# A change to a kernel

A Trainium2 kernel in Tile for eight cores. Each change is traced through the code before it is run; then its result is given, and at the end why.

## The inputs

From the reference program:

~~~python
D_MODEL = 1024
BATCH = 1
SEQ = 256
DEPTH = 2
HEAD_DIM = 64
N_ATTN_HEADS = 8
N_SGU_GROUPS = 8
ATTN_WIDTH = N_ATTN_HEADS * HEAD_DIM
SGU_WIDTH = N_SGU_GROUPS * HEAD_DIM
MIX_WIDTH = ATTN_WIDTH + SGU_WIDTH
IN_COLS = 3 * ATTN_WIDTH + N_ATTN_HEADS + 2 * SGU_WIDTH
Q_BLOCK = 128
CHUNK = 128
D_FF_DENSE = 2816
N_EXPERTS = 8
TOP_K = 2
D_FF_EXPERT = 3584
N_MOD = 6
EPS = 1e-6
N_DENSE = (DEPTH + 1) // 2
N_MOE = DEPTH // 2
kernel_name = "hybrid_fox_sgu_moe_block"
_drawn_inputs = setup_float32
def setup_float32(seed: int = 0) -> dict:
    key = jax.random.key(0)
    ks = jax.random.split(key, 24)
    f32 = jnp.float32
    D = D_MODEL
    def nrm(k, shape, scale):
        return jax.random.normal(k, shape, f32) * scale
    def gain(k, shape):
        return 1.0 + 0.02 * jax.random.normal(k, shape, f32)
    return {
        "x": jax.random.normal(ks[0], (BATCH, SEQ, D), f32),
        "c": jax.random.normal(ks[1], (BATCH, D), f32),
        "w_ada": nrm(ks[2], (DEPTH, D, N_MOD * D), 0.1 * D ** -0.5),
        "b_ada": nrm(ks[3], (DEPTH, N_MOD * D), 0.01),
        "g_pre_mix": gain(ks[4], (DEPTH, D)),
        "g_post_mix": gain(ks[5], (DEPTH, D)),
        "g_pre_ffn": gain(ks[6], (DEPTH, D)),
        "g_post_ffn": gain(ks[7], (DEPTH, D)),
        "w_in": nrm(ks[8], (DEPTH, D, IN_COLS), D ** -0.5),
        "b_forget": jax.random.uniform(ks[9], (DEPTH, N_ATTN_HEADS), f32, 1.0, 5.0),
        "g_v": gain(ks[10], (DEPTH, SGU_WIDTH)),
        "w_spatial": nrm(ks[11], (DEPTH, N_SGU_GROUPS, CHUNK, CHUNK), 0.5 * CHUNK ** -0.5),
        "b_spatial": 1.0 + nrm(ks[12], (DEPTH, N_SGU_GROUPS, CHUNK), 0.1),
        "g_out_attn": gain(ks[13], (DEPTH, ATTN_WIDTH)),
        "g_out_sgu": gain(ks[14], (DEPTH, SGU_WIDTH)),
        "w_out": nrm(ks[15], (DEPTH, MIX_WIDTH, D), MIX_WIDTH ** -0.5),
        "w_gate_up_dense": nrm(ks[16], (N_DENSE, D, 2 * D_FF_DENSE), D ** -0.5),
        "w_down_dense": nrm(ks[17], (N_DENSE, D_FF_DENSE, D), D_FF_DENSE ** -0.5),
        "w_router": nrm(ks[18], (N_MOE, D, N_EXPERTS), D ** -0.5),
        "w_gate_up_exp": nrm(ks[19], (N_MOE, N_EXPERTS, D, 2 * D_FF_EXPERT), D ** -0.5),
        "w_down_exp": nrm(ks[20], (N_MOE, N_EXPERTS, D_FF_EXPERT, D), D_FF_EXPERT ** -0.5),
    }
def setup_float32(seed=0):
    import zlib
    import numpy as np
    out = dict(_drawn_inputs(seed))
    spreads = {}
    factors = {'g_v': 2.96}
    for name, (base, spread) in spreads.items():
        noise = np.random.default_rng([zlib.crc32(name.encode()), seed]).standard_normal(out[name].shape)
        drawn = base * np.exp(spread * noise) if base else spread * noise
        out[name] = __import__('jax').numpy.asarray(drawn.astype(out[name].dtype))
    for name, factor in factors.items():
        out[name] = (out[name] * factor).astype(out[name].dtype)
    return out
def setup_inputs():
    return {k: jnp.asarray(v).astype(jnp.bfloat16) for k, v in setup_float32(0).items()}
~~~

## The kernel

This version passes the check below. Parts that the changes do not touch are left out, as marked.

~~~python
from concourse import mybir, bass
from concourse.masks import make_identity
A = ("core_a", "core_b", "hbm")
BF = mybir.dt.bfloat16
F16 = mybir.dt.float16
F32 = mybir.dt.float32
U32 = mybir.dt.uint32
ACT = mybir.ActivationFunctionType
OP = mybir.AluOpType
AX = mybir.AxisListType
EPS = 1e-6
RG = [list(range(8))]
LNEXP = "natural_log_exp_and_others"
GELU = "gelu_apprx_tanh_and_others"
SILU = "silu_and_others"
GC = 0.044715
GS = 2 * 0.7978845608028654
def input_shard_spec():
    return {
        "b_forget": (None, A),
        "g_v": (None, A),
        "w_spatial": (None, A, None, None),
        "b_spatial": (None, A, None),
        "g_out_attn": (None, A),
        "g_out_sgu": (None, A),
        "w_down_dense": (None, A, None),
        "w_gate_up_exp": (None, "core_a", None, None),
        "w_down_exp": (None, "core_a", ("core_b", "hbm"), None),
    }
def kernel(tc, ins, outs):
# ... lines 31 to 33 left out
    quarter = nc.sync.snap(pid % 4)
    vquad = nc.vector.snap(nc.vector.partition_id() // 4)
    with (
        tc.manual_schedule(engines={mybir.EngineType.Activation, mybir.EngineType.DVE, mybir.EngineType.PE, mybir.EngineType.Pool}),
        tc.sbuf_pool(name="const", bufs=1) as cp,
        tc.sbuf_pool(name="wk", bufs=1) as wk,
        tc.sbuf_pool(name="moe", bufs=2) as mp,
        tc.psum_pool(name="ps", bufs=7) as pp,
        tc.psum_pool(name="pw", bufs=1) as pw,
    ):
        def psum(shape, dt=F32):
            return pp.tile(shape, dt, name="ps", tag="ps")
        epst = cp.tile([128, 1], F32, name="epst")
        nc.vector.memset(epst[:], EPS)
        def table(name):
            nc.scalar.preload_act_table_set(name)
        def rsqrt(dst, src, scale):
            nc.scalar.activation(dst, src, ACT.Ln, scale=scale, bias=epst[:])
            nc.scalar.activation(dst, dst, ACT.Exp, scale=-0.5)
        queue = []
        def enqueue(dst, srcv):
            queue.append((dst, srcv))
        def release(n, after=None):
            for _ in range(n):
                if not queue:
                    return
                dst, srcv = queue.pop(0)
                if callable(dst):
                    dst = dst()
                d = nc.sync.dma_start(out=dst, in_=srcv)
                if after is not None:
                    tc.add_manual_dep(d.ins, after.ins.name,
                                      mybir.DependencyInfo(mybir.DependencyClass.Sync, mybir.DependencyReason.DATA))
        def warm(n, after=None):
            for i in range(n):
                mm = nc.tensor.matmul(wps[:], lhsT=wrm[:, 0:128], rhs=wrm[:], start=True, stop=True)
                if i == 0 and after is not None:
                    tc.add_manual_dep(mm.ins, after.ins.name,
                                      mybir.DependencyInfo(mybir.DependencyClass.Sync, mybir.DependencyReason.DATA))
        cstk = cp.tile([8, 128], BF, name="cstk")
        nc.sync.dma_start(out=cstk[:], in_=ins["c"].rearrange("o (k p) -> (o k) p", p=128))
        xnat = wk.tile([128, 2, 1024], BF, name="xnat", tag="xnat")
        nc.sync.dma_start(out=xnat[:], in_=ins["x"][0].rearrange("(b p) d -> p b d", p=128))
        adasrc = [ins["w_ada"][l].rearrange("(k p) f -> p k f", p=128) for l in range(2)]
        wa0a = wk.tile([128, 8, 256], BF, name="wa0a", tag="ed1")
        nc.sync.dma_start(out=wa0a[:], in_=adasrc[0][:, :, bass.ds(pid * 256, 256)])
        stka = cp.tile([18, 128], BF, name="stka")
        stk = cp.tile([96, 128], BF, name="stk")
        stkb = cp.tile([10, 128], BF, name="stkb")
        PTb = cp.tile([128, 10], F32, name="PTb")
        def b_ada(dst, l, o, st):
            nc.sync.dma_start(out=dst, in_=ins["b_ada"][l][bass.ds(pid * st + o, st)].rearrange("(k p) -> k p", p=128))
        b_ada(stka[0:2, :], 0, 0, 256)
        nc.sync.dma_start(out=stka[2:18, :], in_=ins["g_pre_mix"].rearrange("l (k p) -> (l k) p", p=128))
        def mixer_w(l):
            wn = wk.tile([128, 8, 132], BF, name=f"wn{l}", tag="wn")
            wt = wk.tile([128, 8, 192], BF, name=f"wt{l}", tag="wt")
            wo = wk.tile([128, 1024], BF, name=f"wo{l}", tag="wo")
            s = ins["w_in"][l].rearrange("(k p) f -> p k f", p=128)
            enqueue(wn[:, :, 64:128], s[:, :, bass.ds(pid * 64 + 2056, 64)])
            enqueue(wn[:, :, 128:129], s[:, :, bass.ds(pid + 1536, 1)])
            for dst, o in ((wt[:, :, 0:64], 0), (wt[:, :, 64:128], 1544), (wt[:, :, 128:192], 512), (wn[:, :, 0:64], 1024)):
                enqueue(dst, s[:, :, bass.ds(pid * 64 + o, 64)])
            enqueue(wo[64:128, :], ins["w_out"][l][bass.ds(pid * 64 + 512, 64), :])
            enqueue(wo[0:64, :], ins["w_out"][l][bass.ds(pid * 64, 64), :])
            return wn, wt, wo
        mw = [mixer_w(0), None]
        release(5)
        bfg = cp.tile([128, 2], BF, name="bfg")
        nc.sync.dma_start(out=bfg[:], in_=ins["b_forget"].rearrange("l o -> (l o)").partition_broadcast(128))
        wsp = cp.tile([128, 2, 128], BF, name="wsp")
# ... lines 105 to 111 left out
        bsb = cp.tile([128, 2, 128], BF, name="bsb")
        nc.sync.dma_start(out=bsb[:], in_=ins["b_spatial"].rearrange("l g t -> (l g) t").partition_broadcast(128))
        wa0b = wk.tile([128, 8, 512], BF, name="wa0b", tag="eg0")
        for h in range(2):
            enqueue(wa0b[:, 4 * h:4 * h + 4, :], adasrc[0][:, 4 * h:4 * h + 4, bass.ds(pid * 512 + 2048, 512)])
        wdg = [wk.tile([128, 8, 352], BF, name=f"wdg{w}", tag=("eg1", "ed2")[w]) for w in range(2)]
# ... lines 118 to 120 left out
        wdd = wk.tile([128, 3, 1024], BF, name="wdd", tag="oh")
# ... lines 122 to 124 left out
        wa1 = wk.tile([128, 8, 768], BF, name="wa1", tag="eg2")
# ... lines 126 to 128 left out
        wr_b = cp.tile([128, 8, 8], BF, name="wr_b")
        enqueue(wr_b[:], ins["w_router"][0].rearrange("(k p) e -> p k e", p=128))
        FG = ((0, 2), (2, 2), (4, 3))
        ew = {}
        def expert_loads(e, pool):
            s1 = ins["w_gate_up_exp"][0][e].rearrange("(k p) f -> p k f", p=128)
            s2 = ins["w_down_exp"][0][e].rearrange("(c p) d -> p c d", p=128)
            def tiles(g, cn):
                def f():
                    if (e, g) not in ew:
                        ew[e, g] = (pool.tile([128, 8, 2, cn * 128], BF, name=f"eg{g}", tag=f"eg{g}"),
                                    pool.tile([128, cn, 1024], BF, name=f"ed{g}", tag=f"ed{g}"))
                    return ew[e, g]
                return f
# ... lines 143 to 153 left out
        wrm = cp.tile([128, 512], BF, name="wrm")
        nc.vector.memset(wrm[:], 0.0)
        wps = pw.tile([128, 512], F32, name="wps")
        id32 = cp.tile([128, 128], F32, name="id32")
        make_identity(nc, id32[:])
        idb = cp.tile([128, 128], BF, name="idb")
        nc.vector.tensor_copy(idb[:], id32[:])
        idh = cp.tile([128, 128], F16, name="idh")
        nc.vector.tensor_copy(idh[:], id32[:])
        onesb = cp.tile([128, 128], BF, name="onesb")
        nc.vector.memset(onesb[:], 1.0)
        ones64 = cp.tile([128, 128], BF, name="ones64")
        nc.vector.memset(ones64[:], 1.0 / 64)
        onesh = cp.tile([128, 128], F16, name="onesh")
        nc.vector.memset(onesh[:], 1.0)
        warm(4)
        pc8 = psum([128, 8], BF)
        nc.tensor.transpose(pc8[:], cstk[:], idb[0:8, 0:8])
        csil = cp.tile([128, 8], F32, name="csil")
# ... lines 173 to 175 left out
        chl = cp.tile([128, 8, 2], F16, name="chl")
        nc.vector.tensor_copy(chl[:, :, 0], csil[:])
        nc.vector.tensor_tensor(chl[:, :, 1], csil[:], chl[:, :, 0], op=OP.subtract)
        uo = wk.tile([128, 256], F32, name="uo", tag="t1")
        nc.gpsimd.memset(uo[:], 1.0)
        nc.gpsimd.affine_select(out=uo[:, 0:128], in_=uo[:, 0:128], pattern=[[1, 128]], compare_op=OP.is_ge,
                                fill=0.0, base=0, channel_multiplier=-1)
        uoh = cp.tile([128, 256], F16, name="uoh")
        nc.vector.tensor_copy(uoh[:], uo[:])
        cb32 = wk.tile([128, 256], F32, name="cb32", tag="hfa")
        nc.gpsimd.memset(cb32[:], 0.0)
        nc.gpsimd.affine_select(out=cb32[:, 128:256], in_=cb32[:, 128:256], pattern=[[-1, 128]], compare_op=OP.is_ge,
                                fill=-1.0e30, base=0, channel_multiplier=1)
        cbb = cp.tile([128, 256], BF, name="cbb")
        nc.vector.tensor_copy(cbb[:], cb32[:])
        iot = cp.tile([128, 128], F32, name="iot")
        nc.gpsimd.iota(iot[:], pattern=[[1, 128]], base=1, channel_multiplier=0, allow_small_or_imprecise_dtypes=True)
        ioth = cp.tile([128, 128], F16, name="ioth")
        nc.vector.tensor_copy(ioth[:], iot[:])
        sv = cp.tile([128, 2, 128], F16, name="sv")
        nc.gpsimd.memset(sv[:, :, 0:64], 0.0)
        shf = cp.tile([32, 224], F16, name="shf")
        nc.vector.memset(shf[:], 0.0)
        nc.vector.tensor_copy(shf[:, 96:128], id32[0:32, 0:32])
        qtab = cp.tile([128, 4], F32, name="qtab")
        nc.vector.memset(qtab[:], 0.0)
        nc.vector.memset(qtab[:, 0:1], 1.0)
        nc.vector.memset(qtab[:, 3:4], 1.0)
        ss = wk.tile([128, 2], F32, name="ss")
        xsq = wk.tile([128, 2, 1024], BF, name="xsq", tag="hT")
# ... lines 206 to 208 left out
        xr = wk.tile([128, 2], F32, name="xr")
        rsqrt(xr[:], ss[:], 1.0 / 1024)
        dg = wk.tile([128, 2, 2, 128], F16, name="dg", tag="part0")
# ... lines 212 to 217 left out
        def mod_part(name, w, n, bias, cc, i, ma):
            pm = psum([128, n, 2])
            for j in range(n):
                for k in range(8):
                    nc.tensor.matmul(pm[:, j, :], lhsT=w[:, k, j * 128:(j + 1) * 128], rhs=chl[:, k, :],
                                     start=(k == 0), stop=(k == 7))
            mm = cp.tile([128, n], F32, name=f"mm{name}")
            nc.vector.tensor_reduce(mm[:], pm[:], axis=AX.X, op=OP.add)
            fin = nc.vector.tensor_tensor(mm[:], mm[:], bias, op=OP.add)
            inc = cc.remote_dma_broadcast_einops(ma[:], mm[:], remote_sem=cc.sems[i], repeat="R p j -> S p R j")
            return inc, fin
        def phase(*tiles):
            return tc.collective(replica_groups=RG, shared_outs=[t[:] for t in tiles], sems=len(tiles))
        def mixer_tiles():
            return [wk.tile([128, 8, 4], F32, name="stg", tag="stg")] + [
                wk.tile([128, 8, 288], F16, name=f"rc{i}", tag=f"rc{'AS'[i]}") for i in range(2)]
        def affine(name, g, sc):
            t = cp.tile([128, 8], F32, name=name)
            nc.vector.scalar_tensor_tensor(t[:], sc, 1.0, g, op0=OP.add, op1=OP.mult)
            return t[:]
        pTa = psum([128, 18], BF)
        nc.tensor.transpose(pTa[:], stka[:], idb[0:18, 0:18])
        PTa = cp.tile([128, 18], F32, name="PTa")
        nc.vector.tensor_copy(PTa[:], pTa[:])
        X = cp.tile([128, 8, 32], F32, name="X")
        PT = cp.tile([128, 52], F32, name="PT")
        wspT = [cp.tile([128, 128], BF, name=f"wspT{l}") for l in range(2)]
        bfg32 = cp.tile([128, 2], F32, name="bfg32")
        def late_setup():
            pws = psum([128, 2, 128], BF)
            for l in range(2):
                nc.tensor.transpose(pws[:, l, :], wsp[:, l, :], idb[:])
            pT = psum([128, 52], BF)
            nc.tensor.transpose(pT[:], stk[0:52, :], idb[0:52, 0:52])
            nc.vector.tensor_scalar(bfg32[:], bfg[:], -1.0, None, op0=OP.mult)
            def dve():
                for l in range(2):
                    nc.vector.tensor_tensor(wspT[l][:], pws[:, l, :], uoh[:, 0:128], op=OP.mult)
                nc.vector.tensor_copy(PT[:], pT[:])
            return dve
        def own_tokens():
            px = psum([128, 8, 32], BF)
            for k in range(8):
                nc.tensor.transpose(px[:, k, :], xo_nat[:, k * 128:(k + 1) * 128], idb[0:32, 0:32])
            nc.vector.tensor_copy(X[:], px[:])
        def gain(which, l):
            return PT[:, 16 * which + 8 * l:16 * which + 8 * l + 8]
        def bc_t(v):
            return v.unsqueeze(2).broadcast_to([128, 8, 32])
        def bc_k(v):
            return v.unsqueeze(1).broadcast_to([128, 8, 32])
        def v8(ap):
            return ap.rearrange("p (k t) -> p k t", k=8)
        def vtk(ap):
            return ap.rearrange("p (t k) -> p k t", k=8)
        def rstd(src, tag, nwarm, mid):
            sq = wk.tile([128, 8, 32], BF, name="sq", tag="sq")
            nc.scalar.activation(sq[:], src, ACT.Square)
            mid()
            pr = psum([128, 32])
            for k in range(8):
                nc.tensor.matmul(pr[:], lhsT=onesb[:], rhs=sq[:, k, :], start=(k == 0), stop=(k == 7))
            warm(nwarm)
            r = wk.tile([128, 32], F32, name="rs", tag=tag)
            rsqrt(r[:], pr[:], 1.0 / 1024)
            return bc_k(r[:])
        def post(y, G):
            t1 = wk.tile([128, 8, 32], F32, name="t1", tag="t1")
            rb = rstd(y, "rpost", 5, lambda: nc.vector.tensor_tensor(t1[:], y, bc_t(G), op=OP.mult))
            nc.vector.tensor_tensor(t1[:], t1[:], rb, op=OP.mult)
            nc.vector.tensor_tensor(X[:], X[:], t1[:], op=OP.add)
        def pre(A_, B_, dst, nwarm=12):
            t2 = wk.tile([128, 8, 32], F32, name="t2", tag="t2")
            rb = rstd(X[:], "rpre", nwarm, lambda: nc.vector.tensor_tensor(t2[:], X[:], bc_t(A_), op=OP.mult))
            nc.vector.tensor_tensor(t2[:], t2[:], rb, op=OP.mult)
            return nc.vector.tensor_tensor(dst, t2[:], bc_t(B_), op=OP.add)
        def send_h(cc, i, hT, hs):
            inc = cc.remote_dma_broadcast_einops(hT[:], hs[:], remote_sem=cc.sems[i], repeat="R p e -> S p R e")
            cc.wait_inc(cc.sems[i], inc, acquire=[hT[:]])
            return hT[:].rearrange("p r (t k) -> p k (r t)", k=8)
        def h_tile():
            return wk.tile([128, 8, 256], F16, name="hT", tag="hT")
        def reduce_sum(rc):
            py = psum([128, 256])
            for r in range(8):
                nc.tensor.matmul(py[:], lhsT=idh[:], rhs=rc[:, r, 0:256], start=(r == 0), stop=(r == 7))
            return py
        def evac(k, part, po):
            dst = part[:, :, k * 32:(k + 1) * 32]
            srcv = po[:].rearrange("p (s t) -> p s t", s=8)
            if k in (0, 2, 4, 5, 7):
                return nc.scalar.copy(dst, srcv)
            return nc.vector.tensor_copy(dst, srcv)
        def mixer(l, h, rel, first, between, mid, cc, i0, stg, rcs):
            wn, wt, wo = mw[l]
            Lo, Hi = slice(0, 64), slice(64, 128)
            zb = [psum([128, 68]) for _ in range(2)]
            for k in range(8):
                for b in range(2):
                    nc.tensor.matmul(zb[b][:, 0:65], lhsT=h[:, k, b * 128:(b + 1) * 128], rhs=wn[:, k, 64:129],
                                     start=(k == 0), stop=(k == 7))
            pqu = psum([128, 256])
# ... lines 320 to 325 left out
            svn = wk.tile([128, 2, 64], F32, name="svn", tag="svn")
            st = wk.tile([128, 4], F32, name="st", tag="st")
            scr = wk.tile([128, 64], F32, name="scr", tag="scr")
# ... lines 329 to 335 left out
            fx = wk.tile([128, 2], F32, name="fx", tag="fx")
            for b in range(2):
                nc.vector.tensor_scalar(fx[:, b:b + 1], zb[b][:, 64:65], -1.0, bfg32[:, l:l + 1], op0=OP.mult, op1=OP.add)
            fa = wk.tile([128, 2], F32, name="fa", tag="fa")
            nc.vector.scalar_tensor_tensor(fa[:], fx[:], -1.0, fx[:], op0=OP.mult, op1=OP.min)
            table(LNEXP)
            uu = wk.tile([128, 256], F32, name="uu", tag="uT")
            ua = wk.tile([128, 256], F32, name="ua", tag="y1")
# ... lines 344 to 349 left out
            stf = wk.tile([128, 4], F32, name="stf", tag="stf")
            nl = wk.tile([128, 2], F32, name="nl", tag="nl")
            nlh = wk.tile([128, 2], F16, name="nlh", tag="nlh")
            nll = wk.tile([128, 2], F16, name="nll", tag="nll")
            mean = wk.tile([128, 2], F32, name="mean", tag="mean")
            var = wk.tile([128, 2], F32, name="var", tag="var")
# ... lines 356 to 362 left out
            qT = wk.tile([64, 256], F16, name="qT", tag="qT")
            nc.vector.tensor_scalar(qT[:], pqu[Lo, :], 0.125, None, op0=OP.mult)
            nc.vector.tensor_scalar(var[:], var[:], 0.0, None, op0=OP.max)
            kT = wk.tile([64, 256], F16, name="kT", tag="kT")
# ... lines 367 to 397 left out
            ms = wk.tile([128, 2, 128], F32, name="ms", tag="ms")
            msf = ms[:].rearrange("p b t -> p (b t)")
            P, rs, mx = [], [], []
            for b in range(2):
                n = 128 * (b + 1)
                mx.append(wk.tile([128, 1], F32, name="mx", tag=f"mx{b}"))
                nc.vector.tensor_reduce(mx[b][:], pS[b][:, 0:n], axis=AX.X, op=OP.max, negate=True)
                P.append(wk.tile([128, 256], F16, name="P", tag=f"P{b}"))
                rs.append(wk.tile([128, 1], F32, name="rsum", tag=f"rsum{b}"))
# ... lines 407 to 409 left out
            v = wk.tile([128, 2, 64], F16, name="v", tag="v")
            nc.vector.tensor_copy(v[:], pv[:])
            mT = wk.tile([128, 256], F16, name="mT", tag="mT")
            sqm = wk.tile([128, 256], BF, name="sqm", tag="sqm")
            pO = psum([64, 256])
            PTs = []
            def weights(b):
                nc.vector.reciprocal(rs[b][:], rs[b][:])
                dq = wk.tile([128, 128], F16, name="dq", tag=f"dq{b}")
                nc.vector.tensor_scalar(dq[:], idh[:], rs[b][:], None, op0=OP.mult)
                pPT = psum([128, 256])
                for c in range(b + 1):
                    nc.tensor.matmul(pPT[:, c * 128:(c + 1) * 128], lhsT=P[b][:, c * 128:(c + 1) * 128], rhs=dq[:],
                                     start=True, stop=True)
                t = wk.tile([128, 256], F16, name="PTs", tag=f"PTs{b}")
                nc.scalar.copy(t[:, 0:(b + 1) * 128], pPT[:, 0:(b + 1) * 128])
                PTs.append(t)
# ... lines 427 to 437 left out
            parts = [wk.tile([128, 8, 288], F16, name=f"part{i}", tag=f"part{i}") for i in range(2)]
# ... lines 439 to 455 left out
            for i in range(2):
# ... lines 457 to 460 left out
                rr = wk.tile([128, 32], F32, name="rr", tag=f"rr{i}")
                rsqrt(rr[:], pst[:], 1.0 / 8)
                y = wk.tile([128, 8, 32], F32, name="y", tag=f"y{i}")
# ... lines 464 to 471 left out
        ma = cp.tile([128, 8, 2], F32, name="ma0a")
        mb = cp.tile([128, 8, 4], F32, name="ma0b")
        mt = mixer_tiles()
        with phase(ma, *mt, mb) as cc:
# ... lines 476 to 479 left out
            xo_nat = wk.tile([32, 1024], BF, name="xo_nat", tag="xo_nat")
# ... lines 481 to 483 left out
            h0 = wk.tile([128, 8, 256], F16, name="h0", tag="hk")
            A0 = affine("A0", PTa[:, 2:10], ma[:, 8:16])
            for k in range(8):
# ... lines 487 to 493 left out
                else:
                    nc.scalar.activation(h0[:, k, :], pk[:], ACT.Identity, scale=A0[:, k:k + 1], bias=ma[:, k:k + 1])
            def between0(fin):
                pTb = psum([128, 10], BF)
                nc.tensor.transpose(pTb[:], stkb[:], idb[0:10, 0:10])
                nc.vector.tensor_copy(PTb[:], pTb[:])
                inc, f2 = mod_part("0b", wa0b, 4, PTb[:, 0:4], cc, 4, mb)
                release(5, f2)
                own_tokens()
                warm(4)
                return lambda: cc.wait_inc(cc.sems[4], inc, acquire=[mb[:]])
            mbf = mb[:].rearrange("p r j -> p (r j)")
            def mid0():
                mods["G0"] = affine("G0", gain(0, 0), mbf[:, 0:8])
                mods["Af0"] = affine("Af0", gain(1, 0), mbf[:, 16:24])
                mods["Gf0"] = affine("Gf0", gain(2, 0), mbf[:, 24:32])
# ... lines 510 to 513 left out
        hs = wk.tile([128, 256], F16, name="hs", tag="hs")
        fin = pre(Af0, mb[:, 8:16], vtk(hs[:]))
        hT = h_tile()
        rc = wk.tile([128, 8, 256], F16, name="rc", tag="rcA")
        m1 = cp.tile([128, 8, 6], F32, name="ma1")
        with phase(hT, rc, m1) as cc:
# ... lines 520 to 522 left out
            fa_ = wk.tile([128, 4, 256], F16, name="fact", tag="fact")
            CN = (128, 128, 96)
            for c, cn in enumerate(CN):
# ... lines 526 to 530 left out
                sg = wk.tile([128, 256], F32, name="sg", tag="sg", bufs=2)
                nc.scalar.activation(sg[0:cn, :], pgu[0:cn, 0, :], ACT.Silu)
                nc.vector.tensor_tensor(fa_[0:cn, c, :], sg[0:cn, :], pgu[0:cn, 1, :], op=OP.mult)
            part = wk.tile([128, 8, 256], F16, name="part", tag="part0")
            def down(po, k, c):
                nc.tensor.matmul(po[:], lhsT=wdd[0:CN[c], c, k * 128:(k + 1) * 128], rhs=fa_[0:CN[c], c, :],
                                 start=(c == 0), stop=(c == 2))
# ... lines 538 to 541 left out
            for k in range(4):
                down(pos[k], k, 2)
                evac(k, part, pos[k])
            for k in range(4, 8):
                po = psum([128, 256])
                for c in range(3):
                    down(po, k, c)
                fin = evac(k, part, po)
            table(LNEXP)
            inc = cc.remote_dma_broadcast_einops(rc[:], part[:], remote_sem=cc.sems[1], rearrange="R p S e -> S p R e")
            inc1, fin = mod_part("1", wa1, 6, PTb[:, 4:10], cc, 2, m1)
            release(3, fin)
            cc.wait_inc(cc.sems[1], inc, acquire=[rc[:]])
            cc.wait_inc(cc.sems[2], inc1, acquire=[m1[:]])
        py = reduce_sum(rc)
        warm(2)
        m1 = m1[:].rearrange("p r j -> p (r j)")
        A1, G1, Af1, Gf1 = (affine(n + "1", PTa[:, 10:18] if w is None else gain(w, 1), m1[:, o:o + 8])
                            for n, w, o in (("A", None, 8), ("G", 0, 16), ("Af", 1, 32), ("Gf", 2, 40)))
        post(v8(py[:]), Gf0)
        hs = wk.tile([128, 256], F16, name="hs", tag="hs")
        fin = pre(A1, m1[:, 0:8], vtk(hs[:]))
        table(GELU)
        hT1 = h_tile()
        mt = mixer_tiles()
        def between1(fin):
            release(4, fin)
            warm(5)
        with phase(hT1, *mt) as cc:
            hT1 = send_h(cc, 0, hT1, hs)
            y = mixer(1, hT1, (5,), lambda: None, between1, lambda: None, cc, 1, *mt[:1], mt[1:])
        post(y[:], G1)
        wr = cp.tile([128, 8, 8], F32, name="wr")
        nc.gpsimd.tensor_copy(wr[:], wr_b[:])
        hf = wk.tile([128, 8, 32], F32, name="hfa", tag="hfa")
        fin = pre(Af1, m1[:, 24:32], hf[:], 4)
        hs = wk.tile([128, 256], F16, name="hs", tag="hs")
        nc.scalar.copy(vtk(hs[:]), hf[:])
        pl = psum([32, 8])
        for k in range(8):
# ... lines 582 to 584 left out
        gtg = wk.tile([32, 8, 8], F16, name="gtg")
        ccm = phase(hTg, gtg)
        cc = ccm.__enter__()
        inc = cc.remote_dma_broadcast_einops(hTg[:], hs[:], remote_sem=cc.sems[0], repeat="R p e -> S p R e")
        release(1, fin)
        lg = wk.tile([32, 8], F32, name="lg")
        nc.vector.tensor_copy(lg[:], pl[:])
        tv = wk.tile([32, 8], F32, name="tv")
        ti = wk.tile([32, 8], U32, name="ti")
        nc.vector.max_with_indices(tv[:], ti[:], lg[:])
        gw = wk.tile([32, 2], F32, name="gw")
        nc.vector.tensor_tensor(gw[:, 1:2], tv[:, 1:2], tv[:, 0:1], op=OP.subtract)
        nc.scalar.activation(gw[:, 1:2], gw[:, 1:2], ACT.Exp)
        table(SILU)
        tif = wk.tile([32, 8], F32, name="tif")
        nc.vector.tensor_scalar(tif[:], ti[:], 1.0, None, op0=OP.add)
        nc.vector.tensor_scalar(gw[:, 0:1], gw[:, 1:2], 1.0, None, op0=OP.add)
        nc.vector.reciprocal(gw[:, 0:1], gw[:, 0:1])
        nc.vector.tensor_tensor(gw[:, 1:2], gw[:, 1:2], gw[:, 0:1], op=OP.mult)
        ga = wk.tile([32, 2, 8], F32, name="ga")
        for i in range(2):
            nc.vector.tensor_scalar(ga[:, i, :], iot[0:32, 0:8], tif[:, i:i + 1], gw[:, i:i + 1],
                                    op0=OP.is_equal, op1=OP.mult)
        gt = wk.tile([32, 8], F16, name="gt")
        nc.vector.tensor_tensor(gt[:], ga[:, 0, :], ga[:, 1, :], op=OP.add)
        inc1 = cc.remote_dma_broadcast_einops(gtg[:], gt[:], remote_sem=cc.sems[1], repeat="R p e -> S p R e")
        cc.wait_inc(cc.sems[0], inc, acquire=[hTg[:]])
        cc.wait_inc(cc.sems[1], inc1, acquire=[gtg[:]])
        ccm.__exit__(None, None, None)
        hTg = hTg[:].rearrange("p r (t k) -> p k (r t)", k=8)
        hnat = wk.tile([128, 2, 1024], F16, name="hnat", tag="xnat")
        for b in range(2):
            ph = psum([128, 1024], F16)
            for k in range(8):
                nc.tensor.transpose(ph[:, k * 128:(k + 1) * 128], hTg[:, k, b * 128:(b + 1) * 128], idh[:])
            nc.vector.tensor_copy(hnat[:, b, 0:512], ph[:, 0:512])
            nc.scalar.copy(hnat[:, b, 512:1024], ph[:, 512:1024])
        qf = cp.tile([128, 2], F32, name="qf")
        nc.vector.tensor_copy(qf[:], qtab[:, bass.ds(vquad * 2, 2)])
        pg = psum([128, 2, 8])
        for b in range(2):
            for i in range(4):
                nc.tensor.matmul(pg[:, b, :], lhsT=shf[:, 96 - 32 * i:224 - 32 * i], rhs=gtg[:, 4 * b + i, :],
                                 start=(i == 0), stop=(i == 3))
        g0 = wk.tile([128, 2, 4], F32, name="g0")
        fin = nc.vector.tensor_scalar(g0[:], pg[:, :, 0:4], qf[:, 0:1], None, op0=OP.mult)
        gq = wk.tile([128, 2, 4], F32, name="gq")
        nc.vector.scalar_tensor_tensor(gq[:], pg[:, :, 4:8], qf[:, 1:2], g0[:], op0=OP.mult, op1=OP.add)
        mkh = wk.tile([128, 2, 4], F16, name="mkh")
        nc.vector.tensor_scalar(mkh[:], gq[:], 0.0, None, op0=OP.is_gt)
        release(99, fin)
        pc = psum([128, 2, 4])
        nc.tensor.matmul(pc[:, 0, :], lhsT=uoh[:, 0:128], rhs=mkh[:, 0, :], start=True, stop=True)
        nc.tensor.matmul(pc[:, 1, :], lhsT=onesh[:], rhs=mkh[:, 0, :], start=True, stop=False)
        nc.tensor.matmul(pc[:, 1, :], lhsT=uoh[:, 0:128], rhs=mkh[:, 1, :], start=False, stop=True)
        sl = wk.tile([128, 2, 4], F32, name="sl")
        nc.vector.tensor_tensor(sl[:], pc[:], mkh[:], op=OP.mult)
        ohg = wk.tile([128, 2, 2, 4, 128], F16, name="ohg", tag="oh")
        oh, og = ohg[:, 0], ohg[:, 1]
        xe = [wk.tile([128, 8, 128], F16, name=f"xe{e}", tag=("part1", "rcS", "hk", "fact")[e]) for e in range(4)]
        G = wk.tile([128, 4, 256], F16, name="G")
        for e in range(4):
            for b in range(2):
                nc.vector.tensor_scalar(oh[:, b, e, :], ioth[:], sl[:, b, e:e + 1], None, op0=OP.is_equal)
        for e in range(4):
            for q in range(2):
                pe_ = psum([128, 4, 128])
                for k in range(4):
                    for b in range(2):
                        nc.tensor.matmul(pe_[:, k, :], lhsT=hnat[:, b, (4 * q + k) * 128:(4 * q + k + 1) * 128],
                                         rhs=oh[:, b, e, :], start=(b == 0), stop=(b == 1))
                if q == 0:
                    nc.vector.tensor_copy(xe[e][:, 0:4], pe_[:])
                else:
                    nc.scalar.copy(xe[e][:, 4:8], pe_[:])
        for e in range(4):
            for b in range(2):
                nc.gpsimd.tensor_scalar(og[:, b, e, :], ioth[:], sl[:, b, e:e + 1], gq[:, b, e:e + 1],
                                        op0=OP.is_equal, op1=OP.mult)
        def scatter_table(e):
            pG = psum([128, 256], F16)
            for b in range(2):
                nc.tensor.transpose(pG[:, b * 128:(b + 1) * 128], og[:, b, e, :], idh[:])
            nc.vector.tensor_copy(G[:, e, :], pG[:])
        ye = [wk.tile([128, 1024], F16, name=f"ye{e}", tag=("wn", "wo", "wt", "xo_nat")[e]) for e in range(4)]
        for e in range(4):
            py = [psum([128, 512]) for _ in range(2)]
            pend = []
            def flush():
                c, ac, t2, cl = pend.pop(0)
                for d in range(2):
                    nc.tensor.matmul(py[d][:], lhsT=ac[:], rhs=t2[:, cl, d * 512:(d + 1) * 512],
                                     start=(c == 0), stop=(c == 6))
            for g, (c0, cn) in enumerate(FG):
                t1, t2 = ew[e, g]
                for c in range(cn):
                    pgu = psum([128, 2, 128])
                    for w in range(2):
                        for k in range(8):
                            nc.tensor.matmul(pgu[:, w, :], lhsT=t1[:, k, w, c * 128:(c + 1) * 128], rhs=xe[e][:, k, :],
                                             start=(k == 0), stop=(k == 7))
                    sg = wk.tile([128, 128], F32, name="sge", tag="sge", bufs=2)
                    nc.scalar.activation(sg[:], pgu[:, 0, :], ACT.Silu)
                    ac = wk.tile([128, 128], F16, name="ac", tag="ac", bufs=3)
                    nc.vector.tensor_tensor(ac[:], sg[:], pgu[:, 1, :], op=OP.mult)
                    if pend:
                        flush()
                    pend.append((c0 + c, ac, t2, c))
            scatter_table(e)
            flush()
            nc.vector.tensor_copy(ye[e][:, 0:512], py[0][:])
            nc.scalar.copy(ye[e][:, 512:1024], py[1][:])
        part = wk.tile([128, 8, 256], F16, name="part", tag="part0")
        for k in range(8):
            po = psum([128, 256])
            for e in range(4):
                nc.tensor.matmul(po[:], lhsT=ye[e][:, k * 128:(k + 1) * 128], rhs=G[:, e, :], start=(e == 0), stop=(e == 3))
            evac(k, part, po)
        table(LNEXP)
        rc = wk.tile([128, 8, 256], F16, name="rc", tag="rcA")
        with phase(rc) as cc:
            inc = cc.remote_dma_broadcast_einops(rc[:], part[:], remote_sem=cc.sems[0], rearrange="R p S e -> S p R e")
            cc.wait_inc(cc.sems[0], inc, acquire=[rc[:]])
        py = reduce_sum(rc)
        post(v8(py[:]), Gf1)
        xb = wk.tile([128, 8, 32], BF, name="xb")
        nc.vector.tensor_copy(xb[:], X[:])
        pt = psum([32, 1024], BF)
        for k in range(8):
            nc.tensor.transpose(pt[:, k * 128:(k + 1) * 128], xb[:, k, :], idb[:])
        on = wk.tile([32, 1024], BF, name="on", tag="G")
        nc.vector.tensor_copy(on[:, 0:512], pt[:, 0:512])
        nc.scalar.copy(on[:, 512:1024], pt[:, 512:1024])
        oa = [wk.tile([32, 8, 512], BF, name=f"oa{i}", tag=("oh", "eg0")[i]) for i in range(2)]
        oh_ = out[0].rearrange("(r p) d -> p r d", p=32)
        with tc.collective(replica_groups=RG, shared_outs=[oa[0][:], oa[1][:]], sems=2) as cc:
            incs = [cc.remote_dma_broadcast_einops(oa[i][:], on[:, 512 * i:512 * i + 512], remote_sem=cc.sems[i],
                                                   repeat="R p e -> S p R e") for i in range(2)]
            for i in range(2):
# ... lines 724 to 727 left out
~~~

## The check

Each version is built for the chip and then run in the instruction-level simulator with its race detector on. The run must end, and the outputs must be finite and agree with the reference within bounds. A version can fail by a data race, a semaphore race, a deadlock, NaN or inf, wrong values, a read of memory that it has not written, or a refusal by the build. The simulator fills memory that was never written with NaN and refuses most reads of bytes that still belong to an earlier tile. Tile gives a tile its slot at its first write; tiles of one tag take their slots in the order in which the code first writes them, while other ready work may be reordered; a deadlock over slots is found when the kernel is built.

## Change 1, to the kernel above

~~~diff
--- before.py
+++ after.py
@@ -1,3 +1,4 @@
+from contextlib import ExitStack
 from concourse import mybir, bass
 from concourse.masks import make_identity
 A = ("core_a", "core_b", "hbm")
@@ -38,11 +39,17 @@
         tc.sbuf_pool(name="const", bufs=1) as cp,
         tc.sbuf_pool(name="wk", bufs=1) as wk,
         tc.sbuf_pool(name="moe", bufs=2) as mp,
-        tc.psum_pool(name="ps", bufs=7) as pp,
-        tc.psum_pool(name="pw", bufs=1) as pw,
+        ExitStack() as front,
+        ExitStack() as back,
     ):
+        pw = front.enter_context(tc.psum_pool(name="pw", bufs=1))
+        pp = front.enter_context(tc.psum_pool(name="ps", bufs=7))
+        I32 = mybir.dt.int32
+        front_open = [True]
         def psum(shape, dt=F32):
-            return pp.tile(shape, dt, name="ps", tag="ps")
+            if front_open:
+                return pp.tile(shape, dt, name="ps", tag="ps")
+            return psx(shape, dt)
         epst = cp.tile([128, 1], F32, name="epst")
         nc.vector.memset(epst[:], EPS)
         def table(name):
@@ -188,9 +195,9 @@
                                 fill=-1.0e30, base=0, channel_multiplier=1)
         cbb = cp.tile([128, 256], BF, name="cbb")
         nc.vector.tensor_copy(cbb[:], cb32[:])
-        iot = cp.tile([128, 128], F32, name="iot")
-        nc.gpsimd.iota(iot[:], pattern=[[1, 128]], base=1, channel_multiplier=0, allow_small_or_imprecise_dtypes=True)
-        ioth = cp.tile([128, 128], F16, name="ioth")
+        iot = wk.tile([128, 256], F32, name="iot", tag="t2")
+        nc.gpsimd.iota(iot[:], pattern=[[1, 256]], base=1, channel_multiplier=0, allow_small_or_imprecise_dtypes=True)
+        ioth = cp.tile([128, 256], F16, name="ioth")
         nc.vector.tensor_copy(ioth[:], iot[:])
         sv = cp.tile([128, 2, 128], F16, name="sv")
         nc.gpsimd.memset(sv[:, :, 0:64], 0.0)
@@ -281,9 +288,9 @@
             r = wk.tile([128, 32], F32, name="rs", tag=tag)
             rsqrt(r[:], pr[:], 1.0 / 1024)
             return bc_k(r[:])
-        def post(y, G):
+        def post(y, G, nwarm=5):
             t1 = wk.tile([128, 8, 32], F32, name="t1", tag="t1")
-            rb = rstd(y, "rpost", 5, lambda: nc.vector.tensor_tensor(t1[:], y, bc_t(G), op=OP.mult))
+            rb = rstd(y, "rpost", nwarm, lambda: nc.vector.tensor_tensor(t1[:], y, bc_t(G), op=OP.mult))
             nc.vector.tensor_tensor(t1[:], t1[:], rb, op=OP.mult)
             nc.vector.tensor_tensor(X[:], X[:], t1[:], op=OP.add)
         def pre(A_, B_, dst, nwarm=12):
@@ -569,7 +576,7 @@
             warm(5)
         with phase(hT1, *mt) as cc:
             hT1 = send_h(cc, 0, hT1, hs)
-            y = mixer(1, hT1, (5,), lambda: None, between1, lambda: None, cc, 1, *mt[:1], mt[1:])
+            y = mixer(1, hT1, (4,), lambda: None, between1, lambda: None, cc, 1, *mt[:1], mt[1:])
         post(y[:], G1)
         wr = cp.tile([128, 8, 8], F32, name="wr")
         nc.gpsimd.tensor_copy(wr[:], wr_b[:])
@@ -603,7 +610,7 @@
         nc.vector.tensor_tensor(gw[:, 1:2], gw[:, 1:2], gw[:, 0:1], op=OP.mult)
         ga = wk.tile([32, 2, 8], F32, name="ga")
         for i in range(2):
-            nc.vector.tensor_scalar(ga[:, i, :], iot[0:32, 0:8], tif[:, i:i + 1], gw[:, i:i + 1],
+            nc.vector.tensor_scalar(ga[:, i, :], ioth[0:32, 0:8], tif[:, i:i + 1], gw[:, i:i + 1],
                                     op0=OP.is_equal, op1=OP.mult)
         gt = wk.tile([32, 8], F16, name="gt")
         nc.vector.tensor_tensor(gt[:], ga[:, 0, :], ga[:, 1, :], op=OP.add)
@@ -612,16 +619,27 @@
         cc.wait_inc(cc.sems[1], inc1, acquire=[gtg[:]])
         ccm.__exit__(None, None, None)
         hTg = hTg[:].rearrange("p r (t k) -> p k (r t)", k=8)
+        qf = cp.tile([128, 2], F32, name="qf")
+        nc.vector.tensor_copy(qf[:], qtab[:, bass.ds(vquad * 2, 2)])
+        front.close()
+        front_open.clear()
+        ps_u = back.enter_context(tc.psum_pool(name="ps_u", bufs=1))
+        ps_y = back.enter_context(tc.psum_pool(name="ps_y", bufs=2))
+        ps_x = back.enter_context(tc.psum_pool(name="ps_x", bufs=2))
+        pgus = [ps_u.tile([128, 2, 256], F32, name=f"pgu{i}") for i in range(2)]
+        pov = [ps_u.tile([128, 512], F32, name=f"pov{i}") for i in range(2)]
+        for t in pgus:
+            nc.vector.memset(t[:], 0.0)
+        def psx(shape, dt=F32):
+            return ps_x.tile(shape, dt, name="px", tag="px")
         hnat = wk.tile([128, 2, 1024], F16, name="hnat", tag="xnat")
         for b in range(2):
-            ph = psum([128, 1024], F16)
+            ph = psx([128, 1024], F16)
             for k in range(8):
                 nc.tensor.transpose(ph[:, k * 128:(k + 1) * 128], hTg[:, k, b * 128:(b + 1) * 128], idh[:])
             nc.vector.tensor_copy(hnat[:, b, 0:512], ph[:, 0:512])
             nc.scalar.copy(hnat[:, b, 512:1024], ph[:, 512:1024])
-        qf = cp.tile([128, 2], F32, name="qf")
-        nc.vector.tensor_copy(qf[:], qtab[:, bass.ds(vquad * 2, 2)])
-        pg = psum([128, 2, 8])
+        pg = psx([128, 2, 8])
         for b in range(2):
             for i in range(4):
                 nc.tensor.matmul(pg[:, b, :], lhsT=shf[:, 96 - 32 * i:224 - 32 * i], rhs=gtg[:, 4 * b + i, :],
@@ -633,86 +651,139 @@
         mkh = wk.tile([128, 2, 4], F16, name="mkh")
         nc.vector.tensor_scalar(mkh[:], gq[:], 0.0, None, op0=OP.is_gt)
         release(99, fin)
-        pc = psum([128, 2, 4])
+        pc = psx([128, 3, 4])
+        nc.tensor.matmul(pc[:, 2, :], lhsT=onesh[:], rhs=mkh[:, 0, :], start=True, stop=False)
+        nc.tensor.matmul(pc[:, 2, :], lhsT=onesh[:], rhs=mkh[:, 1, :], start=False, stop=True)
         nc.tensor.matmul(pc[:, 0, :], lhsT=uoh[:, 0:128], rhs=mkh[:, 0, :], start=True, stop=True)
         nc.tensor.matmul(pc[:, 1, :], lhsT=onesh[:], rhs=mkh[:, 0, :], start=True, stop=False)
         nc.tensor.matmul(pc[:, 1, :], lhsT=uoh[:, 0:128], rhs=mkh[:, 1, :], start=False, stop=True)
+        cnt = wk.tile([1, 3, 4], F32, name="cnt")
+        cnti = wk.tile([1, 3, 4], I32, name="cnti")
         sl = wk.tile([128, 2, 4], F32, name="sl")
-        nc.vector.tensor_tensor(sl[:], pc[:], mkh[:], op=OP.mult)
-        ohg = wk.tile([128, 2, 2, 4, 128], F16, name="ohg", tag="oh")
-        oh, og = ohg[:, 0], ohg[:, 1]
-        xe = [wk.tile([128, 8, 128], F16, name=f"xe{e}", tag=("part1", "rcS", "hk", "fact")[e]) for e in range(4)]
-        G = wk.tile([128, 4, 256], F16, name="G")
-        for e in range(4):
+        nc.vector.tensor_scalar(cnti[:, 0, :], pc[0:1, 2, :], 1.0, None, op0=OP.max)
+        nc.vector.tensor_tensor(sl[:], pc[:, 0:2, :], mkh[:], op=OP.mult)
+        oh = wk.tile([128, 2, 4, 256], BF, name="oh", tag="oh")
+        og = wk.tile([128, 2, 4, 256], F16, name="og", tag="hT")
+        def one_hot(e):
             for b in range(2):
                 nc.vector.tensor_scalar(oh[:, b, e, :], ioth[:], sl[:, b, e:e + 1], None, op0=OP.is_equal)
-        for e in range(4):
-            for q in range(2):
-                pe_ = psum([128, 4, 128])
-                for k in range(4):
-                    for b in range(2):
-                        nc.tensor.matmul(pe_[:, k, :], lhsT=hnat[:, b, (4 * q + k) * 128:(4 * q + k + 1) * 128],
-                                         rhs=oh[:, b, e, :], start=(b == 0), stop=(b == 1))
-                if q == 0:
-                    nc.vector.tensor_copy(xe[e][:, 0:4], pe_[:])
-                else:
-                    nc.scalar.copy(xe[e][:, 4:8], pe_[:])
+        one_hot(0)
+        nc.vector.tensor_scalar(cnt[:, 0, :], pc[0:1, 2, :], 128.0, None, op0=OP.is_gt)
+        nc.vector.tensor_scalar(cnti[:, 1, :], cnt[:, 0, :], 511.0, 1.0, op0=OP.mult, op1=OP.add)
+        nc.vector.tensor_scalar(cnti[:, 2, :], cnt[:, 0, :], 255.0, 1.0, op0=OP.mult, op1=OP.add)
+        for e in range(1, 4):
+            one_hot(e)
+        for t in pov:
+            nc.vector.memset(t[:], 0.0)
         for e in range(4):
             for b in range(2):
                 nc.gpsimd.tensor_scalar(og[:, b, e, :], ioth[:], sl[:, b, e:e + 1], gq[:, b, e:e + 1],
                                         op0=OP.is_equal, op1=OP.mult)
+        def width(i, e, mx):
+            r = nc.tensor.shape_register(4 * i + e)
+            n = nc.tensor.value_load(cnti[0:1, i, e:e + 1], min_val=1, max_val=mx)
+            nc.tensor.move_shape([r], [[(1, n)]])
+            return r
+        wtok = [width(0, e, 256) for e in range(4)]
+        wov, wsc = [None] * 4, [None] * 4
+        xe = {}
+        def gather(e, q):
+            if q == 0:
+                xe[e] = wk.tile([128, 8, 256], BF, name=f"xe{e}", tag=("part1", "rcS")[e % 2])
+            pe_ = psx([128, 2, 256])
+            for j in range(2):
+                k = 2 * q + j
+                for b in range(2):
+                    nc.tensor.matmul(pe_[:, j, :].shape_from_register(wtok[e]), lhsT=hnat[:, b, k * 128:(k + 1) * 128],
+                                     rhs=oh[:, b, e, :].shape_from_register(wtok[e]), start=(b == 0), stop=(b == 1))
+            if q % 2 == 0:
+                nc.vector.tensor_copy(xe[e][:, 2 * q:2 * q + 2], pe_[:])
+            else:
+                nc.scalar.copy(xe[e][:, 2 * q:2 * q + 2], pe_[:])
+        G = [wk.tile([128, 4, 256], (F16, BF)[w], name=f"G{w}", tag=("fact", "G1")[w]) for w in range(2)]
         def scatter_table(e):
-            pG = psum([128, 256], F16)
-            for b in range(2):
-                nc.tensor.transpose(pG[:, b * 128:(b + 1) * 128], og[:, b, e, :], idh[:])
-            nc.vector.tensor_copy(G[:, e, :], pG[:])
-        ye = [wk.tile([128, 1024], F16, name=f"ye{e}", tag=("wn", "wo", "wt", "xo_nat")[e]) for e in range(4)]
+            pG = psx([128, 2, 2, 128], F16)
+            for w in range(2):
+                for b in range(2):
+                    nc.tensor.transpose(pG[:, w, b, :], og[:, b, e, w * 128:(w + 1) * 128], idh[:])
+            for w in range(2):
+                nc.vector.tensor_copy(G[w][:, e].rearrange("p (b t) -> p b t", b=2), pG[:, w])
+        ye = {}
+        def ye_tiles(e):
+            if e == 2:
+                t = wk.tile([128, 2, 1024], F16, name="ye2", tag="hk")
+                return t[:, 0], t[:, 1]
+            return [wk.tile([128, 1024], F16, name=f"ye{e}{w}", tag=t)[:]
+                    for w, t in enumerate(("wt", "xo_nat") if e == 1 else ("wn", "wo"))]
+        part = wk.tile([128, 8, 256], F16, name="part", tag="part0")
+        def scatter(es, first):
+            for k in range(8):
+                po = psx([128, 256])
+                if not first:
+                    nc.tensor.matmul(po[:], lhsT=idh[:], rhs=part[:, :, k * 32:(k + 1) * 32], start=True, stop=False)
+                for e in es:
+                    K = slice(k * 128, (k + 1) * 128)
+                    nc.tensor.matmul(po[:].shape_from_register(wsc[e]), lhsT=ye[e][1][:, K],
+                                     rhs=G[1][:, e, :].shape_from_register(wsc[e]), start=(first and e == es[0]), stop=False,
+                                     skip_group_check=True)
+                    nc.tensor.matmul(po[:], lhsT=ye[e][0][:, K], rhs=G[0][:, e, :], start=False, stop=(e == es[-1]),
+                                     skip_group_check=True)
+                fin = evac(k, part, po)
+        for q in range(4):
+            gather(0, q)
         for e in range(4):
-            py = [psum([128, 512]) for _ in range(2)]
+            py = [ps_y.tile([128, 512], F32, name="py", tag="py") for _ in range(2)]
             pend = []
             def flush():
                 c, ac, t2, cl = pend.pop(0)
                 for d in range(2):
-                    nc.tensor.matmul(py[d][:], lhsT=ac[:], rhs=t2[:, cl, d * 512:(d + 1) * 512],
-                                     start=(c == 0), stop=(c == 6))
+                    D = slice(d * 512, (d + 1) * 512)
+                    nc.tensor.matmul(py[d][:], lhsT=ac[:, 0:128], rhs=t2[:, cl, D], start=(c == 0), stop=(c == 6))
+                    nc.tensor.matmul(pov[d][:].shape_from_register(wov[e]), lhsT=ac[:, 128:256],
+                                     rhs=t2[:, cl, D].shape_from_register(wov[e]), start=(c == 0), stop=(c == 6),
+                                     skip_group_check=True)
             for g, (c0, cn) in enumerate(FG):
                 t1, t2 = ew[e, g]
                 for c in range(cn):
-                    pgu = psum([128, 2, 128])
+                    pgu = pgus[(7 * e + c0 + c) % 2]
                     for w in range(2):
                         for k in range(8):
-                            nc.tensor.matmul(pgu[:, w, :], lhsT=t1[:, k, w, c * 128:(c + 1) * 128], rhs=xe[e][:, k, :],
-                                             start=(k == 0), stop=(k == 7))
-                    sg = wk.tile([128, 128], F32, name="sge", tag="sge", bufs=2)
+                            nc.tensor.matmul(pgu[:, w, :].shape_from_register(wtok[e]), lhsT=t1[:, k, w, c * 128:(c + 1) * 128],
+                                             rhs=xe[e][:, k, :].shape_from_register(wtok[e]), start=(k == 0), stop=(k == 7))
+                    sg = wk.tile([128, 256], F32, name="sg", tag="sg", bufs=2)
                     nc.scalar.activation(sg[:], pgu[:, 0, :], ACT.Silu)
-                    ac = wk.tile([128, 128], F16, name="ac", tag="ac", bufs=3)
+                    ac = wk.tile([128, 256], F16, name="ac", tag="ac", bufs=3)
                     nc.vector.tensor_tensor(ac[:], sg[:], pgu[:, 1, :], op=OP.mult)
                     if pend:
                         flush()
+                    elif wov[e] is None:
+                        wov[e], wsc[e] = width(1, e, 512), width(2, e, 256)
                     pend.append((c0 + c, ac, t2, c))
+                    if e < 3 and 2 <= c0 + c < 6:
+                        gather(e + 1, c0 + c - 2)
             scatter_table(e)
+            if e == 3:
+                scatter((0, 1, 2), True)
             flush()
-            nc.vector.tensor_copy(ye[e][:, 0:512], py[0][:])
-            nc.scalar.copy(ye[e][:, 512:1024], py[1][:])
-        part = wk.tile([128, 8, 256], F16, name="part", tag="part0")
-        for k in range(8):
-            po = psum([128, 256])
-            for e in range(4):
-                nc.tensor.matmul(po[:], lhsT=ye[e][:, k * 128:(k + 1) * 128], rhs=G[:, e, :], start=(e == 0), stop=(e == 3))
-            evac(k, part, po)
+            ye[e] = ye_tiles(e)
+            nc.vector.tensor_copy(ye[e][0][:, 0:512], py[0][:])
+            nc.scalar.copy(ye[e][0][:, 512:1024], py[1][:])
+            nc.vector.tensor_copy(ye[e][1][:, 0:512], pov[0][:])
+            nc.scalar.copy(ye[e][1][:, 512:1024], pov[1][:])
+        scatter((3,), False)
         table(LNEXP)
         rc = wk.tile([128, 8, 256], F16, name="rc", tag="rcA")
         with phase(rc) as cc:
             inc = cc.remote_dma_broadcast_einops(rc[:], part[:], remote_sem=cc.sems[0], rearrange="R p S e -> S p R e")
             cc.wait_inc(cc.sems[0], inc, acquire=[rc[:]])
         py = reduce_sum(rc)
-        post(v8(py[:]), Gf1)
+        post(v8(py[:]), Gf1, 0)
         xb = wk.tile([128, 8, 32], BF, name="xb")
         nc.vector.tensor_copy(xb[:], X[:])
         pt = psum([32, 1024], BF)
         for k in range(8):
             nc.tensor.transpose(pt[:, k * 128:(k + 1) * 128], xb[:, k, :], idb[:])
-        on = wk.tile([32, 1024], BF, name="on", tag="G")
+        on = wk.tile([32, 1024], BF, name="on", tag="G1")
         nc.vector.tensor_copy(on[:, 0:512], pt[:, 0:512])
         nc.scalar.copy(on[:, 512:1024], pt[:, 512:1024])
         oa = [wk.tile([32, 8, 512], BF, name=f"oa{i}", tag=("oh", "eg0")[i]) for i in range(2)]
~~~

### Trace

1. Hunks in order.
 - `ExitStack` import. The pools `ps` (7 banks) and `pw` (1 bank) move into `front`; `psum` dispatches on `front_open`.
 - `iot` moves to `wk` tag `t2`, 256 wide; `ioth` becomes [128,256] F16.
 - `post` takes `nwarm`; the mixer 1 release count goes from (5,) to (4,). `ga` reads `ioth`.
 - `qf` moves up. `front` closes; `ps_u` (two `pgu`, two `pov`), `ps_y` (2) and `ps_x` (2) open. The `pgus` are memset.
 - `pc` gets a third row of counts; `cnt`, `cnti`. `oh` is BF in tag `oh`, `og` is F16 in tag `hT`, both 256 wide; the `pov` are memset.
 - `width`, `gather`, `scatter_table`, `ye_tiles`, `scatter` with register shapes; the expert loop and `on` tag `G1`.

2. PSUM space. `pgu` is 2*256*4 = 2048 bytes, one bank; two take 2 banks. `pov` is 512*4, 2 banks. `py` takes 2 and `px` takes 2. The sum is 8 after `front.close()` gives back its 8. Does any later line use `wps` or `pp`? The last `warm` calls are in `rstd`; the only `post` after the close passes 0, so `warm(0)` issues nothing. `psum` then goes to `psx`, which is bound before its first late call in `reduce_sum`. That is sound.

3. `iot` in `t2`: 256*4 = 1024 bytes, the same as the [128,8,32] F32 tile of `pre`. Its printed reader is the copy to `ioth`, after which `pre` takes the slot. `ga` now compares `ioth[0:32, 0:8]`, values 1 to 8, exact in F16; so are values to 256. Closed.

4. Release counts: from mixer 1's release on, each release runs one enqueued load behind, and `release(99, fin)` empties the queue before the experts. The enqueue lines of `expert_loads` are partly left out, so the exact identity of the shifted loads is not visible; the final release catches up.

5. Counts. `pc[:, 2, :]` sums `mkh` over both blocks with `onesh`. `cnti[:, 0, :]` is max(count, 1). With 256 tokens, two experts each, 512 assignments fall on 8 experts, so the mean is 64. For a count at most 128, `cnt` is 0 and rows 1 and 2 of `cnti` are 1; above 128 they are 512 and 256. `value_load` reads each row after DVE writes it: row 0 before `wtok`, rows 1 and 2 before the first `width(1, ...)`, which stands in expert 0's loop. All twelve register numbers 4*i+e are distinct.

6. Slots of `px`. `ph` for b=0 takes slot 0, `ph` for b=1 slot 1, `pg` slot 0, `pc` slot 1, and the first `pe_` slot 0. `ph` is 1024 F16, a whole bank; `pg` writes only 64 bytes. The second `pe_` waits for the DVE reads of `pc`, all of which precede any need for `gather` output. No cycle over slots appears.

7. `gather(0, 0)` by hand, taking a count of 64. `wtok[0]` is 64. For j=0 two matmuls write `pe_[:, 0, 0:64]`; for j=1 two write `pe_[:, 1, 0:64]`. The start flag on j=1 clears written bits over the bank, but the Trainium skill's PSUM page says bits, not data, so j=0's finished sums stay. Then `nc.vector.tensor_copy(xe[e][:, 2 * q:2 * q + 2], pe_[:])` reads all 2*256 columns. Who wrote columns 64 to 255 of each half under the name `pe_`? No line: `for t in pgus` and `for t in pov` memset only the fixed tiles, and `pe_` comes fresh from `psx` with no memset. In bytes, 256..1023 and 1280..2047 of the bank were last written by `ph` of b=0, an earlier tile of this slot.

8. Could those bytes be excused? The consumers read only `xe[e][:, k, :].shape_from_register(wtok[e])`, 64 columns, so the stale columns never reach a product. The arithmetic is indifferent to them. The copy itself is still a read of bytes of another tile, which the check refuses. Only a count of 256 for the expert would make the matmuls cover the tile; that needs every token to choose it. The ACT copies for odd q read `pe_[:]` in the same way, and every expert repeats the pattern. One doubt is left: an ownership record taken from the full static extent of the `pe_` access pattern would hide it.

9. `pgu` has the same partial write of 64 columns and the same full read, by Silu and by the product, but it is a fixed tile memset to 0.0, so columns past the count hold zeros or an earlier expert's finite values. Those give rows of `ye` that meet zero rows of `G`. The contrast with `pe_` confirms that step 7 has no covering write.

10. `pov`: the overflow matmul with width 1 writes column 0; the memset covers the rest, and later experts inherit finite values. `og` columns 128 to 255 are zero when the count is at most 128, so `G[1]` is zero. This closes.

11. `scatter((0, 1, 2), True)`: the first matmul starts with width 1, clearing the bank's bits and setting column 0. The next, full width, adds in column 0 and overwrites the other 255 columns whose bits are clear. All 256 columns are written before `evac`. In the second pass the identity matmul starts at full width, and `evac` rewrites the same `part` columns only after it has read them.

12. Tags: `xe` uses `part1` and `rcS`, 4096 bytes in slots of at least 4608. `xe[2]` is first written during expert 1, after expert 0's reads. `ye[3]` reuses `wn` and `wo` after `scatter((0, 1, 2), True)` has read `ye[0]`. `og` takes tag `hT` after the transposes into `hnat`. F16 against BF in one matmul already occurs in `mod_part`, with `w` and `chl`. SBUF does not grow: `sge` and the old 128-wide `iot` of `cp` go, `ac` gains 768 bytes.

13. Weighing: one fault stands, the full-width copy of a partly written `pe_`, met on the first `gather` before any expert runs and on every schedule. Wrong values are unlikely, since the stale columns are never consumed. The forecast is a refused read of another tile's bytes, with a pass possible only if register-shaped writes count at their full extent.

Verdict before the run: it reads memory that it has not written, or goes out of bounds (chance of passing: 23 in 100).

### Result

The version read memory that it had not written, or went out of bounds.

~~~text
concourse.bass_interp.WorkerFailure: Worker process crashed during simulation: 1 (exit code 1), 2 (exit code 1), 4 (exit code 1), 5 (exit code 1), 6 (exit code 1), 7 (exit code 1), 8 (exit code 1)
Worker 1 raised RuntimeError: Attempt to read data for psum tensor px_1563 (id: 113) accessed memory that's potentially conflicting with
- px_1397 (line 634, id: 108)
(The other workers' errors are in this exception's `raised`, and on stderr.)
~~~

## Trying a fix

Step 7 found it: px_1563 is a pe_ tile, px_1397 the earlier px tile still owning its unwritten bytes; only ph wrote columns that far. One cure is a full write of the tile before its register-shaped matmuls, so gather can memset each pe_, as pgus and pov already are.

~~~diff
--- before.py
+++ after.py
@@ -692,4 +692,5 @@
                 xe[e] = wk.tile([128, 8, 256], BF, name=f"xe{e}", tag=("part1", "rcS")[e % 2])
             pe_ = psx([128, 2, 256])
+            nc.vector.memset(pe_[:], 0.0)
             for j in range(2):
                 k = 2 * q + j
~~~

The memset covers all 512 columns of every pe_, so both the DVE and the ACT copies read bytes of their own tile, and the start flags still overwrite the counted columns. PSUM stays at 8 banks, and each memset waits only for an earlier copy out of the slot. The remaining risk is what the refusal hid: the width 1 start in scatter, the shape registers, or the accuracy of the BF tables. Chance of passing: 80 in 100.

The patched version stopped with an error in the simulator.

~~~text
concourse.bass_interp.WorkerFailure: Worker process crashed during simulation: 1 (exit code 1), 2 (exit code 1), 3 (exit code 1), 4 (exit code 1), 5 (exit code 1), 6 (exit code 1), 7 (exit code 1), 8 (exit code 1)
Worker 1 raised RuntimeError: Attempt to read from psum tensor px_2563 but that data is in the middle of an accumulation group.
(The other workers' errors are in this exception's `raised`, and on stderr.)
~~~

### A second try, on top of the first

The first try's cause was right: px_1563's refusal is gone, and a fault it hid shows. Now px_2563 is read while its group counts as open. The number is a thousand names past the first gather, so it is likely a po of scatter, read by evac. There start and stop are not paired: in scatter((3,), False) the idh matmul opens po without skip_group_check, while the only stop=True carries it and likely closes nothing. pov has no such mix and its reads passed. The change brought this in. A repair has full-width, checked matmuls open and close each po, with register-shaped ones only between: expert 0's G[0] product goes first, and the full-width products drop the flag.

~~~diff
--- before.py
+++ after.py
@@ -725,9 +725,12 @@
                 for e in es:
                     K = slice(k * 128, (k + 1) * 128)
+                    lead = first and e == es[0]
+                    if lead:
+                        nc.tensor.matmul(po[:], lhsT=ye[e][0][:, K], rhs=G[0][:, e, :], start=True, stop=False)
                     nc.tensor.matmul(po[:].shape_from_register(wsc[e]), lhsT=ye[e][1][:, K],
-                                     rhs=G[1][:, e, :].shape_from_register(wsc[e]), start=(first and e == es[0]), stop=False,
+                                     rhs=G[1][:, e, :].shape_from_register(wsc[e]), start=False, stop=False,
                                      skip_group_check=True)
-                    nc.tensor.matmul(po[:], lhsT=ye[e][0][:, K], rhs=G[0][:, e, :], start=False, stop=(e == es[-1]),
-                                     skip_group_check=True)
+                    if not lead:
+                        nc.tensor.matmul(po[:], lhsT=ye[e][0][:, K], rhs=G[0][:, e, :], start=False, stop=(e == es[-1]))
                 fin = evac(k, part, po)
         for q in range(4):
~~~

Both passes now open po at all 256 columns and close it at all 256 with a checked stop, so evac reads a finished group. The sum has the same terms: three experts in the first pass, part plus expert 3 in the second. PSUM space and slots do not move. The risk is a group check that objects to a full-width product after a skipped one, or a later fault in accuracy. Chance of passing: 77 in 100.

The patched version passed the check.

The run confirms both patches together; the patched version was not run on a chip. No run tells which pass of `scatter` held the open group, since one patch changed both. The memset and the group pairing cure the two refusals; the price is 16 whole-bank memsets on DVE, which the first matmuls of each `pe_` wait for. "each memset waits only for an earlier copy" is false: the first follow reads of `pg` and `pc` by `tensor_scalar`, `scalar_tensor_tensor` and `tensor_tensor`.

## Why change 1 failed

The check's statement gives the first rule: most reads of bytes that still belong to an earlier tile are refused. Before the change, the matmuls into `pe_` covered all of it, so its whole-tile copies were safe.

The second message gives the other rule: as it puts it, a read from a PSUM tensor is refused when that data is in the middle of an accumulation group. Before the change each `po` had matmuls of one width, with `start=(e == 0), stop=(e == 3)` and no `skip_group_check`. The change put flagged matmuls after an unflagged start in one pass, and in the other started `po` with a register-shaped matmul and went on at full width, all of them flagged. The runs bear out that the check accepts `po` when full-width, unflagged matmuls open and close it; which of the two mixtures was refused they leave open.

By the code a chip would be harmed by neither, so both patches only quiet the check. `xe` is consumed only through `xe[e][:, k, :].shape_from_register(wtok[e])`, so stale columns reach no product. In `scatter` the old order already gave the right sums, as step 11 shows, and the Trainium skill's PSUM page says that the last-matmul flag has no observable effect on hardware.

The trace in hindsight. The forecast was right, by the right cause. Step 7 decided it: no line writes columns past the count under the name `pe_` before a full-width copy. Its byte ranges, 256..1023 and 1280..2047 for a count of 64, recount correctly; which earlier tile owned them in the failing run is only likely.

The result settles step 8's doubt: the register-shaped write did not count at its full static extent. Step 8's claim that the values are never consumed also stands in the code.

Step 4 (the shifted loads) and step 12's remark that `og` follows the `hT` transposes rest on left-out lines, since the creation of `hTg` is not printed.

Step 13 counted one fault, but the first try uncovered a second in `scatter`. Step 11 followed the written bits and the values there, and its arithmetic holds; it did not ask whether the check would see the group closed. The patched version needed both repairs to pass.

To carry over. When a matmul's output width becomes a register value, check that every later read of that PSUM tile uses the same width, or that another write to that same tile, such as a memset, covers the rest. Where such matmuls share an accumulation group with full-width ones, one form that the check accepts has full-width matmuls without `skip_group_check` open and close it.
